# A change to a kernel

A Trainium2 kernel in raw Bass. Each change is traced through the code before it is run; then its result is given, and at the end why.

## The inputs

From the reference program:

~~~python
D_MODEL = 1024
BATCH = 1
SEQ = 256
DEPTH = 2
HEAD_DIM = 64
ATTN_HEADS = 8
ATTN_WIDTH = ATTN_HEADS * HEAD_DIM
GLA_HEADS = 4
GLA_DK = 64
GLA_DV = 128
GLA_K_WIDTH = GLA_HEADS * GLA_DK
GLA_V_WIDTH = GLA_HEADS * GLA_DV
GLA_GATE_RANK = 16
GLA_TAU = 16.0
GLA_CHUNK = 64
MIX_WIDTH = ATTN_WIDTH + GLA_V_WIDTH
IN_WIDTH = 3 * ATTN_WIDTH + 2 * GLA_K_WIDTH + 2 * GLA_V_WIDTH + GLA_GATE_RANK
D_FF = -(-8 * D_MODEL // (3 * 256)) * 256
ROPE_THETA = 500000.0
ROPE_DIM = HEAD_DIM // 4
DILATED_PATTERNS = ((128, 1), (512, 4), (2048, 16))
N_PATTERNS = len(DILATED_PATTERNS)
N_KEYS = DILATED_PATTERNS[0][0] // DILATED_PATTERNS[0][1] + 1
Q_BLOCK = 128
RMS_EPS = 1e-6
F32 = jnp.float32
DEPTH_2 = 1
N_HEADS_FOX = 8
N_HEADS_MOBA = 8
FOX_WIDTH = N_HEADS_FOX * HEAD_DIM
MOBA_WIDTH = N_HEADS_MOBA * HEAD_DIM
MIX_WIDTH_2 = FOX_WIDTH + MOBA_WIDTH
IN_WIDTH_2 = 3 * FOX_WIDTH + 3 * MOBA_WIDTH + N_HEADS_FOX
MOBA_BLOCK = 256
MOBA_TOPK = 3
MOBA_Q_CHUNK = 64
TOP_K = 4
def setup_inputs(seed=0):
    out = dict(first_inputs(seed))
    for name, value in second_inputs(seed + 1).items():
        if name != "x":
            out[name + "_2"] = value
    return out
def setup_inputs(seed=0):
    import zlib
    import numpy as np
    out = dict(_drawn_inputs(seed))
    spreads = {}
    factors = {'b_ada_2': 4.525,
     'g_pre_mix_2': 6.004,
     'g_post_mix_2': 5.861,
     'b_forget_2': 8.0,
     'rel_bias_2': 3.91,
     'g_pre_ffn_2': 2.726,
     'g_post_ffn_2': 8.0,
     'b_router_2': 6.478,
     'b_gate_up_2': 8.0,
     'b_down_2': 52.876}
    for name, (base, spread) in spreads.items():
        noise = np.random.default_rng([zlib.crc32(name.encode()), seed]).standard_normal(out[name].shape)
        drawn = base * np.exp(spread * noise) if base else spread * noise
        out[name] = jnp.asarray(drawn.astype(out[name].dtype))
    for name, factor in factors.items():
        out[name] = (out[name] * factor).astype(out[name].dtype)
    return out
~~~

## The kernel

This version passes the check below. Parts that the changes do not touch are left out, as marked.

~~~python
import math
from contextlib import ExitStack
import concourse.bass as bass
import numpy as np
from concourse import mybir
P = 128
S = 256
T = S // P
D = 1024
KD = D // P
L = 2
HD = 64
AH = 8
AW = AH * HD
GH, GDV = 4, 128
GK = GH * HD
GR = 16
TAU = 16.0
F = 2816
FB = F // P
NE, TOPK = 32, 4
SLOTS = 64
PARTS = S // SLOTS
FIRST = 1
MIXED = -(-(NE + FIRST * (PARTS - 1)) // 2)
SAME = S * TOPK // (SLOTS + 1)
LEAD = 4
FEWEST = -(-(NE - SAME) // 2)
MORE = (MIXED - FEWEST) // 2
assert FEWEST == LEAD + 5
LISTED = 2 * (MIXED + SAME + 1)
UP_ROWS, DOWN_ROWS = 2, 4
LIMIT, ALPHA = 7.0, 1.702
SIG_LIMIT = 1 / (1 + math.exp(-ALPHA * LIMIT))
EPS = 1e-6
LOWEST, TAKEN = -3.4e38, 3.4e38
SCALE = HD ** -0.5
OFF = 1e30
ROPE = 16
THETA = 500000.0
BUCKETS, MAXDIST = 32, 128
ALIGN = 32
BANK = 512
SLOT = 4096
DENSE_SLOTS = 3
RING = 6
IN_CHUNKS, OUT_CHUNKS = 6, 2
GU_CHUNKS = FB // 2
DN_BLOCKS = 3
# ... lines 50 to 52 left out
assert USES * DENSE_SLOTS == CHUNKS
# ... lines 54 to 66 left out
for _name, _n in (("ident", P), ("before", P), ("before_pair", P), ("iota", LISTED), ("over", 1), ("upto_full", 1),
                  ("over_full", 1), ("odd", 1), ("expert", 1), ("pairs", MIXED), ("bias_to", P), ("unused", 0),
# ... lines 69 to 75 left out
def constants():
# ... lines 77 to 95 left out
    for t in range(T):
        to = slice(0, P) if t == 0 else slice(P, 3 * P)
        d = (t * P + i)[:, None] - np.arange((t + 1) * P)[None, :]
        seen = sum(((d >= 0) & (d <= w) & (d % r == 0)).astype(int) for w, r in ((128, 1), (512, 4), (2048, 16)))
# ... lines 100 to 114 left out
    c["iota"][:] = np.arange(LISTED)
    part, e, never = i // NE, i % NE, 4.0 * S
# ... lines 117 to 119 left out
    order = part // 2 * NE + e
    c["before_pair"][:] = order[:, None] < order[None, :]
    c["odd"][:, 0] = 2 * LEAD + part % 2
    c["expert"][:, 0] = e
    c["pairs"][:] = np.arange(MIXED) * 2
    for h in range(2):
        c["bias_to"][i // NE % 2 == h, h * SLOTS:(h + 1) * SLOTS] = 1
# ... lines 127 to 146 left out
PERG = dict(
    sel_ready=1, selected=1, gathered=2, xt_act=1, xt_dve=1, wt_t=1, wt_ready=1, gu_ready=2, gu_drained=2,
    sig_ready=2, gated=2, actv_ready=2, act_t=2, att_ready=2, dn_half=1, yp_act=1, yp_dve=1, combined=T,
)
CHUNKS_MIXED, CHUNKS_SAME = 12, 6
LEAD_CHUNKS = LEAD * CHUNKS_MIXED + CHUNKS_SAME
EARLY, DEALT = (2, 1), (5, 3, 3, 2, 3, 2, 2, 1)
assert sum(EARLY) + DEALT[0] == KD and sum(DEALT[1:4]) == KD and sum(DEALT[4:]) == KD
MIX_AT, MIX_TILE = (1, OUT_CHUNKS + 1), (OUT_CHUNKS, OUT_CHUNKS + 1)
DN_TAIL = DN_CHUNKS - 2
DN_AT, DN_TILE = [n + 1 + (n >= DN_TAIL) for n in range(DN_CHUNKS)], (DN_TAIL + 1, DN_CHUNKS + 1)
PRE_MIX, ATTN, GLA, POST_MIX, PRE_FFN, POST_FFN = range(6)
IN_ORDER_2 = (0, 1, 2, 3, 5, 4)
USED_2 = [("q_proj", L, 1), ("k_proj", L, 1), ("v_proj", L, 1), ("q_proj", L, 2), ("v_proj", L, 2)]
EXPERT_SLOT, SPARE_SLOT = (0, 1, 3, 4, 2, 5), (RING, RING + 1)
EXPERT_SLOTS = RING + len(SPARE_SLOT)
FIRST_UP, FIRST_DOWN = ((3, 4, 2, 5), (0, 1, 3, 4)), ((SPARE_SLOT[0], 2), (SPARE_SLOT[1], 5))
FIRST_LOADS = [sum(s == n for pair in FIRST_UP + FIRST_DOWN for s in pair) for n in range(EXPERT_SLOTS)]
EXPERT_RING = (0, 1, 3, 4, SPARE_SLOT[0], 2, SPARE_SLOT[1], 5)
def expert_slots():
    at, filled, plan = 0, list(FIRST_LOADS), {}
    def take(chunks, ring=EXPERT_SLOTS):
        nonlocal at
        out = []
        for n in range(chunks):
            s = EXPERT_RING[(at + n % ring) % EXPERT_SLOTS]
            filled[s] += 1
            out.append((s, filled[s]))
        at += chunks
        return out
    for m in range(1, LEAD):
        plan["lead", m] = take(CHUNKS_MIXED)
    plan["first_single"] = take(CHUNKS_SAME)
    for x in range(2):
        plan["early", x] = take(CHUNKS_MIXED)
    plan["single"] = take(CHUNKS_SAME)
    for x in range(2):
        plan["later", x] = take(CHUNKS_MIXED)
    plan["last"] = take(CHUNKS_MIXED, RING)
    return plan
EXPERT_PLAN = expert_slots()
USED = ([(n, 1 + (n in ("gv_proj", "gr_proj"))) for n in ("q_proj", "v_proj", "k_proj", "gv_proj", "gqk_proj", "gr_proj")]
        + [("mix_done", n) for n in MIX_AT] + [("gu_done", n + 1) for n in range(GU_CHUNKS)]
        + [("dn_done", PER["dn_done"] + n) for n in DN_AT])
GAINS = (("mix_pre_norm", 0, KD), ("attn_out_norm", KD, 4), ("gla_out_norm", KD + 4, 4), ("ffn_pre_norm", 2 * KD, KD))
NGAIN = L * 3 * KD
ROWS_2 = (("b_ada_2", NGAIN, 6 * KD), ("g_pre_mix_2", NGAIN + 6 * KD, KD), ("g_pre_ffn_2", NGAIN + 7 * KD, KD),
          ("c_2", NGAIN + 8 * KD, KD), ("gla_b_gate", NGAIN + 9 * KD, 2 * L))
NROWS = NGAIN + 9 * KD + 2 * L
def times(ap, axis, n):
    return ap.unsqueeze(axis).broadcast_to(tuple(ap.shape[:axis]) + (n,) + tuple(ap.shape[axis:]))
def program(nc, A, const, out):
    ctx = ExitStack()
    with ctx:
# ... lines 201 to 211 left out
        ring = sb("ring", [P, RING, SLOT])
# ... lines 213 to 216 left out
        assert NCONST - gone + KD * GR + GK == SLOT and place["WGU"] == place["K"] + 4 * (NCONST + KD * GR)
# ... lines 218 to 233 left out
        PA, PB, PC, PD = (pb(n) for n in ("PA", "PB", "PC", "PD"))
        def k_(name, rows=P):
            a, b = CONST[name]
            return K[0:rows, a:b]
        ident = k_("ident")
# ... lines 239 to 248 left out
        KE = ring[:, 5, 1024:2048].rearrange("p (u a s) -> p u a s", u=2, a=2)
        GV, GRS = (gl(4096 + 1024 * n, 1024).rearrange("p (t n) -> p t n", t=T) for n in (0, 1))
        MERGED = ring[:, 5, 0:T * GH * P].rearrange("p (t h n) -> p t h n", t=T, h=GH)
# ... lines 252 to 255 left out
        ring_r = rounded("ring", [P, RING, SLOT])
        half_rows = lambda ap: ap.rearrange("p (c s) -> p c s", s=S)
        INC_LAYER = [half_rows(ring_r[:, 5, 2 * D:3 * D]), ACTC[:, 4 * D // S:5 * D // S, :]]
        INC_BLOCK = [ACTC[:, 2 * D // S:3 * D // S, :], ACTC[:, 4 * D // S:5 * D // S, :]]
        GROWS = ring[0:NROWS, RING - 1, 0:P]
# ... lines 261 to 264 left out
        ASUM = ring[:, 5, 0:3 * D]
# ... lines 266 to 296 left out
        expert_slot = [ring[:, s, :] for s in range(RING)] + [consts_slot[:, :], arena_slot]
# ... lines 298 to 308 left out
        FLAGS, PLACES = gl(7016, 2), gl(7018, 4)
        NPAIRS, TURNS, UNTURNED = gl(7120, 4), gl(7124, 1), gl(7125, 1)
# ... lines 311 to 324 left out
        S_ = {}
# ... lines 326 to 330 left out
        efull = [sem(f"expert_loaded_{s}") for s in range(EXPERT_SLOTS)]
# ... lines 332 to 346 left out
        filled = sem("filled")
# ... lines 348 to 389 left out
        def layer_chunk(l, i):
            w = lambda name: A[name][bass.ds(l, 1), :, :].rearrange("l (c p) n -> p (l c) n", p=P)
            if i < IN_CHUNKS + OUT_CHUNKS:
                name, n = ("w_in", IN_ORDER[i]) if i < IN_CHUNKS else ("w_out", i - IN_CHUNKS)
                src, rows, width = w(name)[:, :, n * BANK:(n + 1) * BANK], KD, BANK
            elif i < IN_CHUNKS + OUT_CHUNKS + GU_CHUNKS:
                n = i - IN_CHUNKS - OUT_CHUNKS
                return [(w(name)[:, :, n * S:(n + 1) * S], h * KD * S, KD, S)
                        for h, name in enumerate(("w_gate", "w_up"))]
            else:
                n = DN_BLOCKS * (i - IN_CHUNKS - OUT_CHUNKS - GU_CHUNKS)
                rows, width = min(DN_BLOCKS, FB - n), D
                src = w("w_down")[:, n:n + rows, :]
                if rows == 1:
                    return [(src[:, :, h * BANK:(h + 1) * BANK], h * BANK, 1, BANK) for h in range(2)]
            h = rows // 2
            return [(src[:, 0:h, :], 0, h, width), (src[:, h:rows, :], h * width, rows - h, width)]
        @block.sync
        def _(sp):
            sp.dma_start(X[:, :, :], A["x"][0].rearrange("(t p) d -> p t d", p=P)).then_inc(x_loaded, 16)
            for name, at, n in GAINS[2:]:
                sp.dma_start(*gain_rows(name, at, n)).then_inc(gains_loaded, 16)
            rest = CONST["ident"][1]
            for l in range(L):
                for i in range(CHUNKS):
                    s = i % DENSE_SLOTS
                    if i >= DENSE_SLOTS:
                        sp.wait_ge(*upto(USED[i - DENSE_SLOTS][0], l, USED[i - DENSE_SLOTS][1]))
                    else:
                        sp.wait_ge(*upto("dn_done", l, DN_AT[DN_CHUNKS - DENSE_SLOTS + i]))
                    for src, at, rows, width in layer_chunk(l, i):
                        sp.dma_start(ring[:, s, at:at + rows * width].rearrange("p (c n) -> p c n", n=width),
                                     src).then_inc(wfull[s], 16)
                    if l == 0 and i == 1:
                        sp.dma_start(K[:, rest:], const[:, rest:]).then_inc(const_loaded, 16)
            for i in range(IN_CHUNKS + OUT_CHUNKS):
                s = i % DENSE_SLOTS
                if i >= DENSE_SLOTS:
                    sp.wait_ge(*upto(*USED_2[i - DENSE_SLOTS]))
                else:
                    sp.wait_ge(*upto("dn_done", L, DN_AT[DN_CHUNKS - DENSE_SLOTS + i]))
                name, n = ("w_in_2", IN_ORDER_2[i]) if i < IN_CHUNKS else ("w_out_2", i - IN_CHUNKS)
                src = A[name][0].rearrange("(c p) n -> p c n", p=P)[:, :, n * BANK:(n + 1) * BANK]
                for h in range(2):
                    rows = slice(h * KD // 2, (h + 1) * KD // 2)
                    sp.dma_start(ring[:, s, :].rearrange("p (c n) -> p c n", n=BANK)[:, rows, :], src[:, rows, :]) \
                        .then_inc(wfull[s], 16)
            def load_up(e, c, s, wait):
                w = A["w_gate_up_2"][0, bass.ds(e, 1), :, :].rearrange("e (c p r) n -> p (e c) (r n)", p=P, r=UP_ROWS)
                load_slot(s, w[:, c, :], wait)
            def load_down(e, q, s, wait):
                w = A["w_down_2"][0, bass.ds(e, 1), :, :].rearrange("e (q p r) n -> p (e q) (r n)", p=P, r=DOWN_ROWS)
                load_slot(s, w[:, q, :], wait)
            def load_slot(s, src, wait):
                sp.wait_ge(*wait)
                sp.dma_start(expert_slot[s], src).then_inc(efull[s], 16)
            def expert(G, x):
                return sp.value_load(items[0:1, bass.ds(2 * G + x, 1)], min_val=0, max_val=NE - 1)
            def first_expert(x):
                if x < FIRST:
                    return x
                sp.wait_ge(items_ready, 1)
                return sp.value_load(items[0:1, x:x + 1], min_val=0, max_val=NE - 1)
            def used(n):
                return S_["chunk_used"], n
# ... lines 455 to 457 left out
            load_up(e, 2, FIRST_UP[0][2], upto("k_proj", L, 3))
            load_down(e, 0, FIRST_DOWN[0][0], (bias_f, 2))
            load_down(e, 1, FIRST_DOWN[1][0], upto("attended", L, AH))
            load_up(e, 3, FIRST_UP[0][3], upto("attended", L, 2 * AH))
            e = first_expert(1)
            load_up(e, 0, FIRST_UP[1][0], upto("mix_done", L, MIX_AT[0]))
            load_up(e, 1, FIRST_UP[1][1], upto("mix_done", L, MIX_AT[1]))
            load_up(e, 2, FIRST_UP[1][2], used(1))
            load_up(e, 3, FIRST_UP[1][3], used(2))
            load_down(e, 0, FIRST_DOWN[0][1], used(3))
            load_down(e, 1, FIRST_DOWN[1][1], used(4))
            last, late, early, later = pair_counts(sp)
            def load_mixed(G, start, plan, behind):
                slots = [s for s, _ in EXPERT_PLAN[plan]]
                experts = []
                for x in range(2):
                    experts.append(expert(G, x))
                    for c in range(4):
                        load_up(experts[x], c, slots[4 * x + c], used(start + 4 * x + c - behind + 1))
                for q in range(2):
                    for x, e in enumerate(experts):
                        n = 8 + 2 * q + x
                        load_down(e, q, slots[n], used(start + n - behind + 1))
            def load_one(G, start, plan, behind):
                slots = [s for s, _ in EXPERT_PLAN[plan]]
                e = expert(G, 0)
                for c in range(4):
                    load_up(e, c, slots[c], used(start + c - behind + 1))
                for q in range(2):
                    load_down(e, q, slots[4 + q], used(start + 4 + q - behind + 1))
            for m in range(1, LEAD):
                load_mixed(m, m * CHUNKS_MIXED, ("lead", m), EXPERT_SLOTS)
            load_one(LEAD, LEAD * CHUNKS_MIXED, "first_single", EXPERT_SLOTS)
            with sp.Fori(0, early) as k:
                for x in range(2):
                    load_mixed(k * 2 + (LEAD + 1 + x), k * 24 + (LEAD_CHUNKS + 12 * x), ("early", x), EXPERT_SLOTS)
            with sp.Fori(0, late) as h:
                load_one(early * 2 + h + (LEAD + 1), early * 24 + h * CHUNKS_SAME + LEAD_CHUNKS, "single", CHUNKS_SAME)
            with sp.Fori(0, later) as k:
                for x in range(2):
                    load_mixed(early * 2 + late + k * 2 + (LEAD + 1 + x),
                               early * 24 + late * CHUNKS_SAME + k * 24 + (LEAD_CHUNKS + 12 * x), ("later", x), EXPERT_SLOTS)
            with sp.Fori(0, last) as k:
                load_mixed(early * 2 + later * 2 + late + k + (LEAD + 1),
                           early * 24 + later * 24 + late * CHUNKS_SAME + k * CHUNKS_MIXED + LEAD_CHUNKS, "last", RING)
            for t in range(T):
                sp.wait_ge(*upto("x_ready", L, T + t + 1))
                sp.dma_start(out[0, t * P:(t + 1) * P, :], X[:, t, :]).then_inc(stored, 16)
            sp.wait_ge(stored, 16 * T)
        @block.gpsimd
        def _(pool):
            steps = [0]
            def inverse_rms(l, ev, a, b, squares, ready):
                pool.wait_ge(*squares)
                nc.gpsimd.tensor_tensor(st(1, ev, a, b), st(0, ev, a, b), eps[:, a:b], ALU.add) \
# ... lines 513 to 516 left out
            def norms(l, n, post, pre):
                for t in range(T):
                    inverse_rms(l, post, t, t + 1, upto("sq_post", l, T * n + t + 1), S_["rstd_post"])
                    if pre is not None:
                        inverse_rms(l, pre, t, t + 1, upto("sq_pre", l, T + T * n + t + 1), S_["rstd_pre"])
            nc.gpsimd.memset(eps[:, :], EPS)
            nc.gpsimd.memset(half[:, :], -0.5).then_inc(filled, 1)
            nc.gpsimd.memset(ones[:, :], 1.0).then_inc(filled, 1)
            pool.wait_ge(filled, 1)
# ... lines 526 to 528 left out
            with pool.Fori(0, L) as l:
# ... lines 530 to 532 left out
                for _, at, n in GAINS:
                    nc.gpsimd.tensor_copy(GC[:, at:at + n], gain_all[:, bass.ds(l * n + L * at, n)])
                last = nc.gpsimd.tensor_copy(BGATE[:, :], gain_all[:, bass.ds(l * 2 + BGATE_ALL, 2)])
                last.then_inc(S_["gains_ready"], 1)
                nc.gpsimd.memset(ring[:, 5, 0:1024], 0.0).then_inc(S_["zeros_set"], 1)
                row = lambda name: A[name][bass.ds(l, 1), :]
                pool.dma_start(WLOW[:, :, :], A["w_in"][bass.ds(l, 1), :, IN_CHUNKS * BANK:]
                               .rearrange("l (c p) n -> p (l c) n", p=P)).then_inc(S_["gate_weights"], 16)
                pool.dma_start(WGU[:, :], A["gla_w_gate_up"][bass.ds(l, 1), :, :].rearrange("l r n -> (l r) n")) \
                    .then_inc(S_["gate_weights"], 16)
                for n in range(LEVELS):
# ... lines 544 to 548 left out
                    nc.gpsimd.tensor_tensor(KE[:, n % 2], GKT, EDEC, ALU.mult).then_inc(S_["gla_ke"], 1)
# ... lines 550 to 565 left out
            pool.dma_start(WR[:, :, :], A["w_router_2"][0].rearrange("(c p) n -> p c n", p=P)).then_inc(narrow_loaded, 16)
# ... lines 567 to 570 left out
            pool.dma_start(POSTG[:, 0, :], A["g_post_mix_2"].broadcast_to((P, D))).then_inc(gates_loaded, 16)
            pool.dma_start(POSTG[:, 1, :], A["g_post_ffn_2"].broadcast_to((P, D))).then_inc(gates_loaded, 16)
# ... lines 573 to 580 left out
            for part in range(PARTS):
                rows = A["b_gate_up_2"][0].rearrange("e (u h n) -> h e u n", u=2, h=2)[part % 2]
# ... lines 583 to 586 left out
            pool.dma_start(BD, A["b_down_2"][0]).then_inc(narrow_loaded, 16)
            norms(L, 1, POST_FFN, None)
        @block.scalar
        def _(act):
# ... lines 591 to 608 left out
            def fill_rows(l, t):
                act.wait_ge(*upto(("transposed_a", "transposed_b")[t], l, 3))
                for c in range(KD // 2):
                    rows, src = slice(t * P, (t + 1) * P), (PA, PB)[t][:, 0, c * P:(c + 1) * P]
# ... lines 613 to 647 left out
            def rows_coarse(l, n, parts):
                for half, to in enumerate(parts):
# ... lines 650 to 652 left out
                    rows = KD // len(parts)
# ... lines 654 to 676 left out
            act.dma_start(REL[0:BUCKETS, :], A["rel_bias_2"]).then_inc(rel_ready, 16)
            act.dma_start(brow[:, 0:NE], A["b_router_2"].broadcast_to((P, NE))).then_inc(small_loaded, 16)
            act.dma_start(brow[:, NE:NE + AH], A["b_forget_2"].broadcast_to((P, AH))).then_inc(small_loaded, 16)
            with act.Fori(0, L) as l:
# ... lines 681 to 756 left out
                A_(modc[:, bass.ds(l, 1), :], PC[:, 0:1, 0:2 * KD], ACT.Copy).then_inc(S_["ada_cols"], 1)
# ... lines 758 to 761 left out
            def take(pair, done, n, q, k, val):
                if q is not None:
                    act.wait_ge(*upto("q_proj", L, n))
                    A_(q.rearrange("p b s -> p (b s)"), banks(pair), ACT.Copy, scale=-SCALE).then_inc(S_["q_ready"], 1)
                elif k is not None:
                    act.wait_ge(*upto("k_proj", L, n))
                    A_(k.rearrange("p b s -> p (b s)"), banks(pair), ACT.Copy).then_inc(S_["k_ready"], 1)
                else:
                    act.wait_ge(*upto("v_proj", L, n))
                    for t in range(T):
                        last = A_(val[t], pair[:, t, :], ACT.Copy)
                    last.then_inc(S_["v_ready"], 1)
# ... lines 774 to 838 left out
            last, late, early, later = pair_counts(act)
            pairs = early * 2 + later * 2 + late + last + (LEAD + 1)
            with act.Fori(0, pairs) as G:
# ... lines 842 to 853 left out
                act.wait_ge(*pair_("dn_half", G, 1))
# ... lines 855 to 857 left out
        def _(dve):
            v = nc.vector
            steps = [0]
            def then(l, ins):
                ins.then_inc(S_["dve_step"], 1)
                steps[0] += 1
                dve.wait_ge(*upto("dve_step", l, steps[0]))
            def normed(l, n, ev, t):
                dve.wait_ge(*upto("rstd_pre", l, T * n + t + 1))
                v.tensor_scalar(XN[:, t, :], X[:, t, :], st(2, ev, t, t + 1), None, ALU.mult).then_inc(S_["pre_ready"], 1)
            def fill_rows(l, t):
                dve.wait_ge(*upto(("transposed_a", "transposed_b")[t], l, 3))
                for c in range(KD // 2, KD):
                    rows, src = slice(t * P, (t + 1) * P), (PA, PB)[t][:, 1, (c - KD // 2) * P:(c - KD // 2 + 1) * P]
# ... lines 872 to 887 left out
            def residual(l, n, post, pre):
                for t in range(T):
# ... lines 890 to 893 left out
                    behind = t and n == 0
# ... lines 895 to 921 left out
            def rows_fine(l, n, rest, parts):
                dve.wait_ge(*upto("ht_coarse", l, n + 1))
                for half, rounding in enumerate(parts):
                    rows = slice(half * KD // len(parts), (half + 1) * KD // len(parts))
# ... lines 926 to 931 left out
            def modulation(l, some):
                for s in some:
# ... lines 934 to 938 left out
                    else:
                        dve.wait_ge(*upto("ada_used", l, s))
                        ins = v.scalar_tensor_tensor(acc, w, cc[:, kc:kc + 1], acc, ALU.mult, ALU.add)
# ... lines 942 to 947 left out
            def rope(l, raw, rot, cos, sin, tmp, add, ready):
                dve.wait_ge(const_loaded, 16)
                dve.wait_ge(*upto(ready[0] + "_raw", l, 1))
                v.tensor_tensor(tmp, raw, times(k_(cos), 1, 4), ALU.mult).then_inc(S_["dve_step"], 1)
# ... lines 952 to 956 left out
                add().then_inc(S_[ready], 1)
# ... lines 958 to 989 left out
            def scaled_q(l, n):
# ... lines 991 to 995 left out
                v.tensor_tensor(QE[:, n % 2], GQ, EDEC, ALU.mult).then_inc(S_["gla_qe"], 1)
# ... lines 997 to 1015 left out
            dve.wait_ge(filled, 2)
            with dve.Fori(0, L) as l:
# ... lines 1018 to 1064 left out
                v.tensor_reduce(st(0, GLA, 0, T * GH), ar(1024, 1024).rearrange("p (g n) -> p g n", n=GDV), X_AXIS,
                                ALU.add).then_inc(S_["sq_gla"], 1)
# ... lines 1067 to 1085 left out
                for i in range(GU_CHUNKS):
# ... lines 1087 to 1089 left out
                    v.tensor_tensor(HID[:, i % 2], SG, gate_up_bank(i)[:, :, S:2 * S], ALU.mult).then_inc(S_["act_done"], 1)
# ... lines 1091 to 1099 left out
                v.tensor_copy(ring[:, 5, bass.ds(3 * D - l * D, D)], banks(PA)).then_inc(S_["ada_rows"], 1)
# ... lines 1101 to 1131 left out
            v.tensor_tensor(LF[:, 0], PB[:, 0, 0:T * AH].rearrange("p (t h) -> p t h", t=T),
                            times(brow[:, NE:NE + AH], 1, T), ALU.add).then_inc(forget_in, 1)
# ... lines 1134 to 1141 left out
            for h in range(AH):
# ... lines 1143 to 1146 left out
                for t in range(T):
                    part = slice(0, P) if t == 0 else slice(P, 3 * P)
                    last = v.scalar_tensor_tensor(BIAS_F[:, h, part], row[:, 0:(t + 1) * P], LF[:, 2, t, h:h + 1],
                                                  k_("causal")[:, part], ALU.subtract, ALU.add)
# ... lines 1151 to 1153 left out
            for h in range(2 * AH):
# ... lines 1155 to 1158 left out
                elif h in (AH + 5, AH + 7):
# ... lines 1160 to 1167 left out
            def select(G, slot_of, gate_of):
                for t in range(T):
                    last = v.tensor_tensor(SELG[:, t], times(k_("iota")[:, 1:1 + SLOTS], 1, 2),
# ... lines 1171 to 1173 left out
                for t in range(T):
                    last = v.tensor_tensor(WG[:, t], SELG[:, t], times(gate_of(t), 2, SLOTS), ALU.mult)
                last.then_inc(S_["sel_ready"], 1)
            for t in range(T):
                v.memset(PADDED(t)[:, NE:], LOWEST)
            dve.wait_ge(router_counts, 1)
            for t in range(T):
                last = v.tensor_tensor(LOG(t), PA[:, 0, t * NE:(t + 1) * NE], brow[:, 0:NE], ALU.add)
            then(L, last)
            for t in range(T):
                last = v.max(TOP(t), LOG(t))
            then(L, last)
            for t in range(T):
                last = v.memset(TOP(t)[:, TOPK:8], LOWEST)
            then(L, last)
            for t in range(T):
                last = v.match_replace(LEFT(t), TOP(t), PADDED(t), TAKEN)
            then(L, last)
            for t in range(T):
                last = v.tensor_tensor(MASK(t).rearrange("p (r e) -> p r e", e=NE), times(LEFT(t)[:, 0:NE], 1, PARTS),
                                       times(LOG(t), 1, PARTS), ALU.not_equal)
            last.then_inc(mask_ready, 1)
            for t in range(T):
                last = v.tensor_scalar(TSUM(t, 0), TOP(t)[:, 0:1], -1.0, None, ALU.mult)
            last.then_inc(top_ready, 1)
            def flags():
                dve.wait_ge(mask_ready, 1)
                dve.wait_ge(router_counts, 2)
                count = PA[:, 0, 2 * NE:2 * NE + 1]
                then(L, v.tensor_tensor(OTHER[:, 0:1], count, k_("upto_full"), ALU.is_le))
                v.scalar_tensor_tensor(FLAGS[:, 0:1], count, k_("over"), OTHER[:, 0:1], ALU.is_gt, ALU.mult)
                v.tensor_tensor(FLAGS[:, 1:2], count, k_("over_full"), ALU.is_gt).then_inc(flags_ready, 1)
                for t in range(T):
                    last = v.scalar_tensor_tensor(RK[:, t, 0:NE], PA[:, 0, t * NE:(t + 1) * NE], 1.0, MASK(t)[:, 0:NE], ALU.add, ALU.mult)
                then(L, last)
                for t in range(T):
                    for r in range(1, PARTS):
                        last = v.tensor_scalar(RK[:, t, r * NE:(r + 1) * NE], RK[:, t, 0:NE], float(-r * SLOTS), None, ALU.add)
# ... lines 1212 to 1214 left out
            for t in range(T):
                last = v.reciprocal(TSUM(t, 2), TSUM(t, 1))
            then(L, last)
            for t in range(T):
                last = v.scalar_tensor_tensor(GATE[:, t, :].rearrange("p (r e) -> p r e", e=NE), times(WEIGHT(t), 1, PARTS),
                                              TSUM(t, 2), MASK(t).rearrange("p (r e) -> p r e", e=NE), ALU.mult, ALU.mult)
            last.then_inc(gated_rows, 1)
            dve.wait_ge(routed, 1)
            dve.wait_ge(router_counts, 3)
            then(L, v.tensor_copy(PLACES, PB[:, 0, 0:4]))
            more, total = OTHER[:, 8:8 + MORE], OTHER[:, 1:2]
            v.tensor_tensor(PLACES[:, 1:2], PLACES[:, 1:2], k_("odd"), ALU.add)
            v.tensor_scalar(more, k_("iota")[:, LEAD + 1:LEAD + 1 + MORE], 4.0, PLACES[:, 2:3], ALU.mult, ALU.is_lt)
            v.tensor_scalar(total, PLACES[:, 3:4], -2.0, 2.0, ALU.add, ALU.max)
            then(L, v.tensor_scalar(OTHER[:, 0:1], PLACES[:, 0:1], 2.0 * LEAD, 2.0, ALU.is_ge, ALU.mult))
            v.tensor_scalar(OTHER[:, 2:3], more[:, 1:2], 4.0, 2.0 * LEAD + 4, ALU.mult, ALU.add)
            v.tensor_scalar(OTHER[:, 3:4], more[:, 1:2], 4.0, 4.0, ALU.mult, ALU.add)
            v.tensor_reduce(OTHER[:, 7:8], more, X_AXIS, ALU.add)
            then(L, v.tensor_tensor(OTHER[:, 6:7], PLACES[:, 0:1], OTHER[:, 0:1], ALU.add))
            v.tensor_scalar(OTHER[:, 4:5], PLACES[:, 0:1], OTHER[:, 2:3], total, ALU.is_ge, ALU.mult)
            then(L, v.tensor_scalar(OTHER[:, 5:6], PLACES[:, 1:2], 2.0 * LEAD + 2, OTHER[:, 3:4], ALU.is_ge, ALU.mult))
            v.tensor_scalar(NPAIRS[:, 1:2], total, 0.5, None, ALU.mult)
            v.tensor_scalar(NPAIRS[:, 2:3], more[:, 1:2], 1.0, None, ALU.add)
            v.scalar_tensor_tensor(NPAIRS[:, 3:4], OTHER[:, 7:8], 1.0, more[:, 1:2], ALU.add, ALU.subtract)
            v.tensor_tensor(PLACES[:, 0:1], OTHER[:, 6:7], OTHER[:, 4:5], ALU.add)
            then(L, v.tensor_tensor(PLACES[:, 1:2], PLACES[:, 1:2], OTHER[:, 5:6], ALU.add))
            v.tensor_scalar(PERM, k_("iota"), PLACES[:, 0:1], FLAGS[:, 0:1], ALU.is_equal, ALU.mult)
            then(L, v.tensor_scalar(OTHER, k_("iota"), PLACES[:, 1:2], FLAGS[:, 1:2], ALU.is_equal, ALU.mult))
            v.tensor_tensor(PERM, PERM, OTHER, ALU.add).then_inc(perm_ready, 1)
            v.tensor_tensor(TURNS, NPAIRS[:, 2:3], NPAIRS[:, 3:4], ALU.add)
            then(L, v.tensor_scalar(PAIRF[:, LEAD:MIXED], k_("pairs")[:, LEAD:MIXED], PLACES[:, 2:3], None, ALU.is_lt))
            then(L, v.tensor_reduce(UNTURNED, PAIRF[:, LEAD:MIXED], X_AXIS, ALU.add))
            then(L, v.scalar_tensor_tensor(NPAIRS[:, 0:1], TURNS, -2.0, UNTURNED, ALU.mult, ALU.add))
            v.tensor_copy(items[:, LISTED:LISTED + 4], NPAIRS)
            dve.wait_ge(items_done, 1)
            v.tensor_copy(items[0:1, 0:LISTED], PB[0:1, 0, 4:4 + LISTED]).then_inc(items_ready, 1)
            v.tensor_copy(SLOT_OF, PB[:, 0, LISTS:LISTS + T * LISTED].rearrange("p (t n) -> p t n", t=T))
            then(L, v.tensor_copy(GATE_OF, PB[:, 0, LISTS + T * LISTED:LISTS + 2 * T * LISTED].rearrange("p (t n) -> p t n", t=T)))
            def take_rows(G):
                dve.wait_ge(*pair_("gathered", G, 2))
                v.tensor_copy(XT[:, KD // 2:KD, :].rearrange("p c n -> p (c n)"), PB[:, 1, :]).then_inc(S_["xt_dve"], 1)
            select(0, lambda t: SLOT_OF[:, t, 0:2], lambda t: GATE_OF[:, t, 0:2])
            then(L, v.tensor_copy(EXPERT_OF, PB[:, 0, 4:4 + LISTED]))
            last, late, early, later = pair_counts(dve)
            def select_biases(G):
                for x in range(2):
                    v.scalar_tensor_tensor(BIAS_OF[x], k_("expert").broadcast_to((P, P)), EXPERT_OF[:, bass.ds(2 * G + x, 1)], k_("bias_to"),
                                           ALU.is_equal, ALU.mult).then_inc(bias_chosen, 1)
# ... lines 1263 to 1266 left out
            v.scalar_tensor_tensor(BIAS[half, BANK:D], BIASES[half, BANK:D], 1.0, BIAS[half, BANK:D], ALU.add, ALU.subtract)
            select_biases(0)
            def items_pair(G, used):
                for x in range(2):
                    dve.wait_ge(*pair_("gu_ready", G, x + 1))
                    v.tensor_scalar(XL, (PA, PB)[x][:, 1, :], 1 - LIMIT, 1 + LIMIT, ALU.max, ALU.min).then_inc(S_["gu_drained"], 1)
                    dve.wait_ge(*pair_("gu_drained", G, x + 1))
                    dve.wait_ge(*pair_("sig_ready", G, x + 1))
                    v.scalar_tensor_tensor(GATED, (PA, PB)[x][:, 0, :], LIMIT, XL, ALU.min, ALU.mult).then_inc(S_["gated"], 1)
                    dve.wait_ge(*pair_("gated", G, x + 1))
                    if x:
                        dve.wait_ge(*pair_("act_t", G, 1))
                    v.scalar_tensor_tensor(ACTV, SIG, SIG_LIMIT, GATED, ALU.min, ALU.mult).then_inc(S_["actv_ready"], 1)
                    dve.wait_ge(*pair_("actv_ready", G, x + 1))
                    if x == 0:
                        dve.wait_ge(*pair_("wt_t", G, 1))
                        select(G + 1, lambda t: SLOT_OF[:, t, bass.ds(2 * G + 2, 2)], lambda t: GATE_OF[:, t, bass.ds(2 * G + 2, 2)])
                take_rows(G + 1)
                dve.wait_ge(S_["chunk_used"], used)
                v.tensor_copy(YP[:, BANK:D], PB[:, 0, :]).then_inc(S_["yp_dve"], 1)
                select_biases(G + 1)
            with dve.Fori(0, LEAD) as m:
                items_pair(m, m * CHUNKS_MIXED + CHUNKS_MIXED)
            items_pair(LEAD, LEAD_CHUNKS)
            with dve.Fori(0, early * 2) as k:
                items_pair(k + (LEAD + 1), k * CHUNKS_MIXED + (LEAD_CHUNKS + CHUNKS_MIXED))
            with dve.Fori(0, late) as h:
                items_pair(early * 2 + h + (LEAD + 1), early * 24 + h * CHUNKS_SAME + (LEAD_CHUNKS + CHUNKS_SAME))
            with dve.Fori(0, later * 2 + last) as k:
                items_pair(early * 2 + late + k + (LEAD + 1),
                           early * 24 + late * CHUNKS_SAME + k * CHUNKS_MIXED + (LEAD_CHUNKS + CHUNKS_MIXED))
            residual(L, 1, POST_FFN, None)
        @block.tensor
        def _(pe):
# ... lines 1301 to 1304 left out
            def weights(l, i):
                pe.wait_ge(*chunk_loaded(l, i))
                return ring[:, i % DENSE_SLOTS, :]
# ... lines 1308 to 1319 left out
            def transpose_mixed(l, half):
                if half == 0 and l is not L:
# ... lines 1322 to 1370 left out
            def split_product(l, k, acc, t, c):
                wf, wc = (w.rearrange("p (c n) -> p c n", n=BANK) for w in split(l, k)[2:])
                rows, whole = slice(t * P, (t + 1) * P), (INC_BLOCK if l is L else INC_LAYER)[2 * c // KD]
# ... lines 1374 to 1388 left out
            def project_out(l):
# ... lines 1390 to 1409 left out
                for t in range(T):
                    acc, rows = (PC, PD)[t][:, 1, :], slice(t * P, (t + 1) * P)
# ... lines 1412 to 1479 left out
            pe.wait_ge(filled, 2)
            with pe.Fori(0, L) as l:
# ... lines 1482 to 1535 left out
                for i in range(GU_CHUNKS):
# ... lines 1537 to 1540 left out
                    for t in range(T):
                        acc = gate_up_bank(i)[:, t, :].rearrange("p (u n) -> p u n", u=2)
                        rows = slice(t * P, (t + 1) * P)
# ... lines 1544 to 1559 left out
                for tiles, blocks in (*((t, range(DN_BLOCKS)) for t in one), (both, range(DN_BLOCKS, tail)),
# ... lines 1561 to 1563 left out
                    for f in blocks:
# ... lines 1565 to 1576 left out
                        for t in tiles:
                            rows = slice(t * P, (t + 1) * P)
# ... lines 1579 to 1612 left out
            mm(PD[0:AH, 0, :], REL[:, :], k_("bucket", BUCKETS + 1), start=True, stop=True).then_inc(dist_done, 1)
# ... lines 1614 to 1684 left out
            mm(PB[:, 0, 0:1], k_("before"), FLAGS[:, 0:1], start=True, stop=True)
            mm(PB[:, 0, 1:2], k_("before_pair"), FLAGS[:, 1:2], start=True, stop=True)
# ... lines 1687 to 1706 left out
            for u in range(2):
                for t in range(T):
                    mm(PB[:, 0, LISTS + (T * u + t) * LISTED:LISTS + (T * u + t + 1) * LISTED], PARTED[:, u, t * P:(t + 1) * P], PERM,
                       start=True, stop=True)
            mm(PB[:, 0, 4:4 + LISTED], k_("expert").broadcast_to((P, P)), PERM, start=True, stop=True).then_inc(items_done, 1)
            def gate_up_chunk(x, k, slot, loaded):
                pe.wait_ge(efull[slot], loaded)
                for c in (2 * k, 2 * k + 1):
                    for u in range(2):
                        for h in range(2):
                            at = (c % 2) * 2 * D + (2 * u + h) * BANK
                            last = mm((PA, PB)[x][h * SLOTS:(h + 1) * SLOTS, u, :], XT[:, c, x * SLOTS:(x + 1) * SLOTS],
                                      expert_slot[slot][:, at:at + BANK], start=c == 0, stop=c == KD - 1)
# ... lines 1720 to 1726 left out
            def transpose_gated(G, x):
                pe.wait_ge(*pair_("actv_ready", G, x + 1))
                for j in range(DOWN_ROWS):
                    last = nc.tensor.transpose((PA, PB)[x][:, 0, j * P:(j + 1) * P],
                                               ACTV.rearrange("a (p r) -> a r p", r=DOWN_ROWS)[:, j, :], ident)
# ... lines 1732 to 1737 left out
            def two_experts(G, slots, loaded):
                for x in range(2):
                    if x == 1:
                        pe.wait_ge(*pair_("wt_ready", G, 1))
                    for k in range(4):
                        last = gate_up_chunk(x, k, slots[4 * x + k], loaded[4 * x + k])
# ... lines 1744 to 1749 left out
            def one_expert(G, slots, loaded):
                transpose_weights(G)
                for k in range(4):
                    for x in range(2):
                        if k == 0 and x == 1:
                            pe.wait_ge(*pair_("wt_ready", G, 1))
                        last = gate_up_chunk(x, k, slots[k], loaded[k])
                        if k == 3 and x == 0:
                            gate_up_bias(G, 0)
                    last.then_inc(S_["chunk_used"], 1)
                gate_up_bias(G, 1)
                transpose_gated(G, 0)
            def down(slots, loaded, used, between=None):
                def product(q, j, n):
                    for x in range(2):
                        last = mm((PA, PB)[n][x * SLOTS:(x + 1) * SLOTS, 0, :], ATT[x][:, j, q, :],
                                  expert_slot[slots[q][x]][:, j * D + n * BANK:j * D + (n + 1) * BANK],
                                  start=q + j == 0, stop=q + j == 4)
                    return last
                for q in range(2):
                    if q and between is not None:
                        between()
                    for x in range(2):
                        pe.wait_ge(efull[slots[q][x]], loaded[q][x])
                    if q == 0:
                        for j in range(4):
                            for n in range(2):
                                last = product(q, j, n)
                    else:
                        for n in range(2):
                            for j in range(4):
                                last = product(q, j, n)
                            if n == 0:
                                last.then_inc(S_["dn_half"], 1)
                    last.then_inc(S_["chunk_used"], used)
            def items_pair(G, gate_ups, ups, downs):
                pe.wait_ge(*pair_("xt_act", G, 1))
                gate_ups(G, *ups)
                pe.wait_ge(*pair_("sel_ready", G + 1, 1))
                gather(0)
                pe.wait_ge(*pair_("gu_drained", G, 2))
                gather(1, range(1))
                transpose_gated(G, 1)
                gather(1, range(1, KD // 2))
                pe.wait_ge(*pair_("att_ready", G, 2))
                down(*downs)
                for n in range(2):
                    pe.wait_ge(*pair_(("yp_act", "yp_dve")[n], G, 1))
                    for t in range(T):
                        last = mm((PC, PD)[t][:, n, :], WT[:, t * P:(t + 1) * P], YP[:, n * BANK:(n + 1) * BANK], start=False,
                                  stop=True, skip_group_check=True)
                        if n == 1:
                            last.then_inc(S_["combined"], 1)
# ... lines 1803 to 1807 left out
            def first_pair():
                up = FIRST_UP[0] + FIRST_UP[1]
                ups = (up, [16 * up[:n + 1].count(s) for n, s in enumerate(up)])
                downs = [[16 * FIRST_LOADS[s] for s in pair] for pair in FIRST_DOWN]
                items_pair(0, two_experts, ups, (FIRST_DOWN, downs, 2))
            def down_pairs(slots, values, x_of):
                return ([[slots[4 + q]] * 2 for q in range(2)], [[values[4 + q]] * 2 for q in range(2)]) if x_of == 1 else \
                    ([slots[8 + 2 * q:10 + 2 * q] for q in range(2)], [values[8 + 2 * q:10 + 2 * q] for q in range(2)])
            last, late, early, later = pair_counts(pe)
            singles = [s for s, _ in EXPERT_PLAN["single"]]
            def fills(plan, loops, single_pairs):
                slots = [s for s, _ in EXPERT_PLAN[plan]]
                values = [single_pairs * 16 + (loops + 16 * (n - 1)) if s in singles and single_pairs is not None else loops + 16 * n
                          for s, n in EXPERT_PLAN[plan]]
                return slots, values
            def mixed_pair(G, plan, loops=0, single_pairs=None, between=None):
                slots, values = fills(plan, loops, single_pairs)
                items_pair(G, two_experts, (slots, values), (*down_pairs(slots, values, 2), 2, between))
            def same_pair(G, plan, loops=0):
                slots, values = fills(plan, loops, None)
                items_pair(G, one_expert, (slots, values), (*down_pairs(slots, values, 1), 1))
            first_pair()
            def down_biases():
                pe.wait_ge(narrow_loaded, 48)
                for t in range(T):
                    for n in range(2):
                        mm((PC, PD)[t][:, n, :], PARTED[0:NE, 1, t * P:(t + 1) * P], BD[:, n * BANK:(n + 1) * BANK], start=False,
                           stop=True, skip_group_check=True)
            for m in range(1, LEAD):
                mixed_pair(m, ("lead", m), between=down_biases if m == 1 else None)
            same_pair(LEAD, "first_single")
            with pe.Fori(0, early) as k:
                for x in range(2):
                    mixed_pair(k * 2 + (LEAD + 1 + x), ("early", x), k * 48)
            with pe.Fori(0, late) as h:
                same_pair(early * 2 + h + (LEAD + 1), "single", early * 48 + h * 16 - 48)
            with pe.Fori(0, later) as k:
                for x in range(2):
                    mixed_pair(early * 2 + late + k * 2 + (LEAD + 1 + x), ("later", x), early * 48 + k * 48 - 48, late)
            with pe.Fori(0, last) as k:
                mixed_pair(early * 2 + later * 2 + late + k + (LEAD + 1), "last", early * 48 + later * 48 + k * 32 - 96, late)
_INS = ["x", "mix_pre_norm", "mix_post_norm", "ffn_pre_norm", "ffn_post_norm", "w_in", "gla_w_gate_up",
        "gla_b_gate", "gla_out_norm", "attn_out_norm", "w_out", "w_gate", "w_up", "w_down", "c_2", "w_ada_2",
        "b_ada_2", "g_pre_mix_2", "g_post_mix_2", "w_in_2", "b_forget_2", "rel_bias_2", "w_out_2", "g_pre_ffn_2",
        "g_post_ffn_2", "w_router_2", "b_router_2", "w_gate_up_2", "b_gate_up_2", "w_down_2", "b_down_2"]
def kernel(**inputs):
    import concourse.bacc as bacc
    from concourse.bass_utils import run_bass_kernel_spmd
    nc = bacc.Bacc("TRN2", target_bir_lowering=False, num_devices=1)
    arrays, A = {}, {}
    for name in _INS:
        a = np.ascontiguousarray(inputs[name])
        arrays[name] = a
        A[name] = nc.dram_tensor(name, a.shape, mybir.dt.from_np(a.dtype), kind="ExternalInput").ap()
# ... lines 1862 to 1864 left out
    program(nc, A, const, out)
    return run_bass_kernel_spmd(nc, [arrays], core_ids=[0]).results[0]["out"]
~~~

## The check

Each version is built for the chip and then run in the instruction-level simulator with its race detector on. The run must end, and the outputs must be finite and agree with the reference within bounds. A version can fail by a data race, a semaphore race, a deadlock, NaN or inf, wrong values, a read of memory that it has not written, or a refusal by the build. The simulator fills memory that was never written with NaN and refuses most reads of bytes that still belong to an earlier tile.

## Change 1, to the kernel above

~~~diff
--- before.py
+++ after.py
@@ -162,15 +162,16 @@
 EXPERT_SLOTS = RING + len(SPARE_SLOT)
 FIRST_UP, FIRST_DOWN = ((3, 4, 2, 5), (0, 1, 3, 4)), ((SPARE_SLOT[0], 2), (SPARE_SLOT[1], 5))
 FIRST_LOADS = [sum(s == n for pair in FIRST_UP + FIRST_DOWN for s in pair) for n in range(EXPERT_SLOTS)]
+LAST_PARTS = (1,) * (CHUNKS_MIXED - 2) + (DOWN_ROWS,) * 2
 EXPERT_RING = (0, 1, 3, 4, SPARE_SLOT[0], 2, SPARE_SLOT[1], 5)
 def expert_slots():
     at, filled, plan = 0, list(FIRST_LOADS), {}
-    def take(chunks, ring=EXPERT_SLOTS):
+    def take(chunks, ring=EXPERT_SLOTS, parts=(1,) * CHUNKS_MIXED):
         nonlocal at
         out = []
         for n in range(chunks):
             s = EXPERT_RING[(at + n % ring) % EXPERT_SLOTS]
-            filled[s] += 1
+            filled[s] += parts[n]
             out.append((s, filled[s]))
         at += chunks
         return out
@@ -182,7 +183,7 @@
     plan["single"] = take(CHUNKS_SAME)
     for x in range(2):
         plan["later", x] = take(CHUNKS_MIXED)
-    plan["last"] = take(CHUNKS_MIXED, RING)
+    plan["last"] = take(CHUNKS_MIXED, RING, LAST_PARTS)
     return plan
 EXPERT_PLAN = expert_slots()
 USED = ([(n, 1 + (n in ("gv_proj", "gr_proj"))) for n in ("q_proj", "v_proj", "k_proj", "gv_proj", "gqk_proj", "gr_proj")]
@@ -467,6 +468,13 @@
             load_down(e, 0, FIRST_DOWN[0][1], used(3))
             load_down(e, 1, FIRST_DOWN[1][1], used(4))
             last, late, early, later = pair_counts(sp)
+            def load_down_rows(experts, slots, start):
+                for j in range(DOWN_ROWS):
+                    for x, e in enumerate(experts):
+                        w = A["w_down_2"][0, bass.ds(e, 1), :, :].rearrange("e (q p r) n -> p (e q) r n", p=P, r=DOWN_ROWS)
+                        if j == 0:
+                            sp.wait_ge(*used(start + x))
+                        sp.dma_start(expert_slot[slots[x]][:, j * D:(j + 1) * D], w[:, 1, j, :]).then_inc(efull[slots[x]], 16)
             def load_mixed(G, start, plan, behind):
                 slots = [s for s, _ in EXPERT_PLAN[plan]]
                 experts = []
@@ -475,6 +483,9 @@
                     for c in range(4):
                         load_up(experts[x], c, slots[4 * x + c], used(start + 4 * x + c - behind + 1))
                 for q in range(2):
+                    if q and plan == "last":
+                        load_down_rows(experts, slots[10:12], start + 10 - behind + 1)
+                        continue
                     for x, e in enumerate(experts):
                         n = 8 + 2 * q + x
                         load_down(e, q, slots[n], used(start + n - behind + 1))
@@ -1759,7 +1770,7 @@
                     last.then_inc(S_["chunk_used"], 1)
                 gate_up_bias(G, 1)
                 transpose_gated(G, 0)
-            def down(slots, loaded, used, between=None):
+            def down(slots, loaded, used, between=None, rows=1):
                 def product(q, j, n):
                     for x in range(2):
                         last = mm((PA, PB)[n][x * SLOTS:(x + 1) * SLOTS, 0, :], ATT[x][:, j, q, :],
@@ -1770,8 +1781,17 @@
                     if q and between is not None:
                         between()
                     for x in range(2):
-                        pe.wait_ge(efull[slots[q][x]], loaded[q][x])
-                    if q == 0:
+                        if q == 0 or rows == 1:
+                            pe.wait_ge(efull[slots[q][x]], loaded[q][x])
+                    if q and rows > 1:
+                        for j in range(4):
+                            for x in range(2):
+                                pe.wait_ge(efull[slots[q][x]], loaded[q][x] + 16 * (j + 1 - rows))
+                            for n in range(2):
+                                last = product(q, j, n)
+                                if j == 3 and n == 0:
+                                    last.then_inc(S_["dn_half"], 1)
+                    elif q == 0:
                         for j in range(4):
                             for n in range(2):
                                 last = product(q, j, n)
@@ -1820,9 +1840,14 @@
                 values = [single_pairs * 16 + (loops + 16 * (n - 1)) if s in singles and single_pairs is not None else loops + 16 * n
                           for s, n in EXPERT_PLAN[plan]]
                 return slots, values
-            def mixed_pair(G, plan, loops=0, single_pairs=None, between=None):
+            def mixed_pair(G, plan, loops=0, single_pairs=None, between=None, again=None):
                 slots, values = fills(plan, loops, single_pairs)
-                items_pair(G, two_experts, (slots, values), (*down_pairs(slots, values, 2), 2, between))
+                rows = 1
+                if again is not None:
+                    rows = DOWN_ROWS
+                    each = [16 * sum(p for p, s in zip(LAST_PARTS, slots) if s == slot) for slot in slots]
+                    values = [again * n + v for n, v in zip(each, values)]
+                items_pair(G, two_experts, (slots, values), (*down_pairs(slots, values, 2), 2, between, rows))
             def same_pair(G, plan, loops=0):
                 slots, values = fills(plan, loops, None)
                 items_pair(G, one_expert, (slots, values), (*down_pairs(slots, values, 1), 1))
@@ -1845,7 +1870,7 @@
                 for x in range(2):
                     mixed_pair(early * 2 + late + k * 2 + (LEAD + 1 + x), ("later", x), early * 48 + k * 48 - 48, late)
             with pe.Fori(0, last) as k:
-                mixed_pair(early * 2 + later * 2 + late + k + (LEAD + 1), "last", early * 48 + later * 48 + k * 32 - 96, late)
+                mixed_pair(early * 2 + later * 2 + late + k + (LEAD + 1), "last", early * 48 + later * 48 - 96, late, again=k)
 _INS = ["x", "mix_pre_norm", "mix_post_norm", "ffn_pre_norm", "ffn_post_norm", "w_in", "gla_w_gate_up",
         "gla_b_gate", "gla_out_norm", "attn_out_norm", "w_out", "w_gate", "w_up", "w_down", "c_2", "w_ada_2",
         "b_ada_2", "g_pre_mix_2", "g_post_mix_2", "w_in_2", "b_forget_2", "rel_bias_2", "w_out_2", "g_pre_ffn_2",
~~~

### Trace

1. Hunks in order.
 - `LAST_PARTS` is new: ten ones, then `(DOWN_ROWS,) * 2` with `DOWN_ROWS` = 4.
 - `take` gains `parts`; only the "last" plan passes `LAST_PARTS`, which alters its fill counts.
 - `load_down_rows` is new on the SP queue: eight DMAs into two expert slots, each adding 16 to `efull[slot]`.
 - `load_mixed` sends q = 1 of "last" there.
 - `down` gains `rows`; with `rows` > 1, q = 1 waits per row, runs j outside n, and moves the `dn_half` increment. Banks: bank 0 of PA and PB.
 - `mixed_pair` gains `again`, which scales the wait values by trip. The final loop passes `again=k` and drops `k * 32`.

2. Is the "last" plan reached at all? MIXED = 18, FEWEST = 9, LEAD = 4, MORE = 4. `NPAIRS[:, 0:1]` is UNTURNED − 2·TURNS.
 - With 9 mixed pairs UNTURNED = 5; no `more` is set, TURNS = 2, so the count is 1.
 - With 10 pairs it is 6 − 4 = 2. With 11 (21 or 22 items) it is 7 − 6 = 1. With 18 it is 14 − 12 = 2.
 - `pair_counts` is left out; its first name `last` is taken to be this value, and the order in the tuple fits. The loop then runs once or twice on every routing, so the new code executes.

3. Which slots does "last" use? `at` is 36 after the leads, 42 after `first_single`, 66 after early, 72 after single and 96 after later; 96 % 8 = 0. With ring 6, n = 0..11 gives slots 0,1,3,4,6,2,0,1,3,4,6,2. Chunks 10 and 11 land in slots 6 and 2, which chunks 4 and 5 also used.

4. Do the fill counts agree with the DMAs? Let slot 6 stand at b before a trip. Chunk 4 takes it to b+1 and chunk 10 to b+1+4 = b+5 units of 16. Four row DMAs of 16 each supply 64, so the end value is right. Slot 2 is the same.

5. Do later trips agree? `each` is 16·(1+4) = 80 for slots 6 and 2, and 32 for the others. On trip k = 0 nothing is added. On k = 1 slot 6's chunk 4 is awaited at 80 + 16(b+1), the value after a full first trip plus one load. Slots 0,1,3,4 get 32, as `k * 32` gave before. The `loops` and `late` terms are unchanged. No value is unreachable, so no deadlock arises from the counts.

6. Are the overwrite guards kept? `load_down_rows(experts, slots[10:12], start + 10 - behind + 1)` with behind = 6 passes start+5, and `used(start + x)` gives start+5 for slot 6 and start+6 for slot 2. These are the former values for n = 10 and n = 11: chunks 4 and 5 of the same trip have been used. Rows j = 1..3 follow j = 0 on SP after those waits. No row overwrites data still wanted.

7. Are address and shape right? The view `"e (q p r) n -> p (e q) r n"` indexed `[:, 1, j, :]` is [128, 1024]. The old view merged (r n), so row j lay at columns j·1024..(j+1)·1024, and the new destination `[:, j * D:(j + 1) * D]` is exactly that. All four fit in 4096. `product` reads `j * D + n * BANK`, which stays inside row j. Bounds close.

8. Does the new order of products hurt PSUM? Accumulation starts at `q + j == 0` and stops at `q + j == 4`, so q = 1, j = 3 still ends it. PA and PB alternate by n as they already do for q = 0. The `dn_half` increment sits on the x = 1 product of j = 3, n = 0, after which only PB is written. TensorE completes matmuls in program order, so the scalar engine's read of PA, behind `dn_half`, meets no later PA write. The final product carries `chunk_used`; it is another instruction than the `dn_half` one. This closes with the same promise to both readers.

9. Are the arguments passed correctly? `items_pair` unpacks `down(slots, loaded, used, between, rows)`; `mixed_pair` supplies two lists, 2, `between` and `rows`. `first_pair` and `same_pair` leave `rows` at 1 and take the old path. For q = 0 the wait still happens. For q = 1 with rows = 4 the up-front wait is skipped and the row waits replace it.

10. What do the row waits prove? The wait is `efull[slots[q][x]]` at `loaded[q][x] + 16 * (j + 1 - rows)`: loaded − 48, −32, −16, 0. With base B the value after chunk 4, these are B+16, B+32, B+48, B+64. The four increments come from four DMAs issued by
 `sp.dma_start(expert_slot[slots[x]][:, j * D:(j + 1) * D], w[:, 1, j, :]).then_inc(efull[slots[x]], 16)`.
 SP waits only when `j == 0`. Nothing makes SP wait for row 0 to land before it issues row 1 on the same semaphore, so up to four DMAs are in flight on `efull[6]`, and four on `efull[2]`.

11. Could issue order on SP rescue it? The Trainium skill's DMA page says a DMA's 16 is a sum of increments posted by engines that finish independently, that completion is not FIFO per issuing engine, and that with two DMAs in flight on one semaphore a wait for the first's total can pass early because the second's increments fill the count. It asks for one semaphore per in-flight slot.
 Here, for x = 0: each row has 128 partitions, hence 16 engines. If engines 0..7 have finished row 0 and row 1 of slot 6, the count is B+16 while engines 8..15 still owe row 0. The PE wait for j = 0 passes, and `product(1, 0, n)` reads partitions 64..127 of row 0 unwritten by that DMA. They still hold chunk 4's gate/up weights, finite but wrong.

12. Does the passing code already lean on such a partial wait? In the printed loads, each `efull` slot has one DMA per refill, and the next refill comes only after a `chunk_used` wait. `wfull[s]` does take two DMAs per chunk, but the line that sets its awaited value, in `chunk_loaded`, is left out. No printed line shows an intermediate DMA count used as proof of one part. Only j = 3, at the full total, is sound; j = 0, 1 and 2 can each be met by other rows' increments.

13. Weighing. Slots, addresses, counts, PSUM order and reuse guards all close. What remains is the wait at B+16, B+32 and B+48 on a semaphore that several unordered DMAs raise, in a loop that runs on every routing. It is first met at the first q = 1 product of the first "last" trip. The stale weight reads and wrong values are consequences that need an unlucky schedule, while the ambiguity of the wait is there on every schedule. The forecast is a semaphore race; the remaining doubt is whether the detector orders DMAs issued on one queue.

Verdict before the run: it fails with a semaphore race (chance of passing: 24 in 100).

### Result

The version failed with a semaphore race.

~~~text
SemaphoreRace: PE (I-9401) waits for semaphore $200 expert_loaded_6 >= 384, which can be met by SP (I-1436) (incremented it to 384) and also by SP (I-1469) (incremented it to 432): on hardware the wait may pass after either.
~~~

## Trying a fix

Step 10 found this fault. PE's row-0 wait, `expert_loaded_6` >= 384, is B+16 with B = 368. Another unwaited SP row reaches 432 = B+64. Row 0 can keep `efull`; rows 1 to 3 need separate semaphores. New allocations were refused, so idle `efull[7]`, `efull[5]` and `stored` serve.

~~~diff
--- before.py
+++ after.py
@@ -163,5 +163,5 @@
 FIRST_UP, FIRST_DOWN = ((3, 4, 2, 5), (0, 1, 3, 4)), ((SPARE_SLOT[0], 2), (SPARE_SLOT[1], 5))
 FIRST_LOADS = [sum(s == n for pair in FIRST_UP + FIRST_DOWN for s in pair) for n in range(EXPERT_SLOTS)]
-LAST_PARTS = (1,) * (CHUNKS_MIXED - 2) + (DOWN_ROWS,) * 2
+LAST_PARTS = (1,) * CHUNKS_MIXED
 EXPERT_RING = (0, 1, 3, 4, SPARE_SLOT[0], 2, SPARE_SLOT[1], 5)
 def expert_slots():
@@ -389,4 +389,6 @@
             return GROWS[at:at + n, :], A[name].rearrange("l (c p) -> (l c) p", p=P)
         block = ctx.enter_context(nc.Block())
+        def row_loaded(slot, j):
+            return (efull[slot], *(efull[s] for s in EXPERT_RING[RING:]), stored)[j]
         def layer_chunk(l, i):
             w = lambda name: A[name][bass.ds(l, 1), :, :].rearrange("l (c p) n -> p (l c) n", p=P)
@@ -475,5 +477,6 @@
                         if j == 0:
                             sp.wait_ge(*used(start + x))
-                        sp.dma_start(expert_slot[slots[x]][:, j * D:(j + 1) * D], w[:, 1, j, :]).then_inc(efull[slots[x]], 16)
+                        sp.dma_start(expert_slot[slots[x]][:, j * D:(j + 1) * D], w[:, 1, j, :]) \
+                            .then_inc(row_loaded(slots[x], j), 16)
             def load_mixed(G, start, plan, behind):
                 slots = [s for s, _ in EXPERT_PLAN[plan]]
@@ -515,5 +518,5 @@
                 sp.wait_ge(*upto("x_ready", L, T + t + 1))
                 sp.dma_start(out[0, t * P:(t + 1) * P, :], X[:, t, :]).then_inc(stored, 16)
-            sp.wait_ge(stored, 16 * T)
+            sp.wait_ge(stored, last * 32 + 16 * T)
         @block.gpsimd
         def _(pool):
@@ -1771,5 +1774,5 @@
                 gate_up_bias(G, 1)
                 transpose_gated(G, 0)
-            def down(slots, loaded, used, between=None, rows=1):
+            def down(slots, loaded, used, between=None, rows=None):
                 def product(q, j, n):
                     for x in range(2):
@@ -1782,10 +1785,9 @@
                         between()
                     for x in range(2):
-                        if q == 0 or rows == 1:
-                            pe.wait_ge(efull[slots[q][x]], loaded[q][x])
-                    if q and rows > 1:
+                        pe.wait_ge(efull[slots[q][x]], loaded[q][x])
+                    if q and rows is not None:
                         for j in range(4):
-                            for x in range(2):
-                                pe.wait_ge(efull[slots[q][x]], loaded[q][x] + 16 * (j + 1 - rows))
+                            if j:
+                                pe.wait_ge(row_loaded(slots[q][0], j), rows[j - 1])
                             for n in range(2):
                                 last = product(q, j, n)
@@ -1843,7 +1845,9 @@
             def mixed_pair(G, plan, loops=0, single_pairs=None, between=None, again=None):
                 slots, values = fills(plan, loops, single_pairs)
-                rows = 1
+                rows = None
                 if again is not None:
-                    rows = DOWN_ROWS
+                    before = dict(EXPERT_PLAN["later", 1])
+                    rows = [again * 32 + (single_pairs * 16 + (loops + 16 * (before[s] + 1))) for s in EXPERT_RING[RING:]]
+                    rows.append(again * 32 + 32)
                     each = [16 * sum(p for p, s in zip(LAST_PARTS, slots) if s == slot) for slot in slots]
                     values = [again * n + v for n, v in zip(each, values)]
~~~

Row 0 adds the only unawaited 16 on each slot's own semaphore. Rows 1, 2 and 3 add 32 per trip on `efull[7]`, `efull[5]` and `stored`, each awaited at its full total, and the next trip follows through `chunk_used`. No semaphore is added. The risks are the dynamic base 16(n-1) plus loop terms, and SP's final wait, now `last * 32 + 16 * T`; both match the printed increments. Chance of passing: 85 in 100.

The patched version passed the check.

The pass confirms that rows 1, 2 and 3 can be awaited on `efull[7]`, `efull[5]` and `stored` with the bases used; it was not run on a chip. The patch cures the fault and keeps the four row loads and waits. It gives up no overlap, though `LAST_PARTS`, now all ones, changes no count. That no left-out line raises or waits on `efull[7]`, `efull[5]` or `stored` in the same stretch cannot be read here; only the pass bears on it. "New allocations were refused" rests on no printed line or run. No other printed place needs mending.

## Why change 1 failed

The rule is on the Trainium skill's DMA page: completion is not FIFO per issuing engine, so with two DMAs in flight on one semaphore a wait for an intermediate total can pass early. Among DMAs' increments of one semaphore, one that a wait does not count is safe only if it is ordered after the wait or after the increments counted; the row loads gave neither.

Before the change, each expert slot's refill was one DMA, and the next refill followed a `chunk_used` wait.

A chip could be harmed too: the page reports stale reads from such early waits, and here they would return old gate/up weights; not run.

The trace in hindsight. Steps 10 and 11 decided it, and both hold: four DMAs on one semaphore, with SP waiting only at j = 0, against intermediate waits.

The result settles step 13's doubt for these row loads: the checker does not take their increments of one semaphore to land in order, though SP issues them on one queue. It also bears out step 2's reading that the "last" loop runs, which rested on the left-out `pair_counts`. Step 8's claim about the scalar engine's read of PA rests on left-out lines; the patched version keeps that order of products and passed. The wrong weights of step 11 were not seen in any run.

To carry over. When several DMAs that may be in flight together raise the same semaphore, check whether any wait uses an intermediate total. Unless each increment that the wait does not count is ordered after the wait or after the increments that it counts, only the full total shows that a given part has landed; issue order alone does not give that ordering.
